# Slot budget of the feed-forward phase: staging of the Strassen-style half-block sums and of the hidden blocks that follow the first four

A Trainium2 kernel in Tile, reviewed for correctness before it was run.

## The reference

~~~python
import math
import jax
import jax.numpy as jnp
from jax import lax
import numpy as np
D_MODEL = 1024
BATCH = 1
SEQ = 512
DEPTH = 2
EPS = 1e-6
ROPE_THETA = 500000.0
Q_BLOCK = 128
D_FF = 2816
NEG_BIG = -1e30
FORCE_SCORE = 1e9
A_HEADS = 6
A_Q_RANK = 192
A_KV_RANK = 128
A_NOPE = 64
A_ROPE = 32
A_V = 64
B_HEADS = 6
B_KV_GROUPS = 2
B_HPG = B_HEADS // B_KV_GROUPS
B_DH = 64
B_ROT = B_DH // 4
CMP_LEN = 32
CMP_STRIDE = 16
SLC_LEN = 64
SLC_TOPN = 16
WINDOW = 512
C_HEADS = 4
C_DH = 32
C_ROT = C_DH // 4
MIX_WIDTH = A_HEADS * A_V + B_HEADS * B_DH + C_HEADS * 2 * C_DH
A_COLS = A_Q_RANK + A_KV_RANK + A_ROPE
B_COLS = B_HEADS * B_DH + 6 * B_KV_GROUPS * B_DH + 3 * B_HEADS
C_COLS = 3 * C_HEADS * 2 * C_DH
IN_COLS = A_COLS + B_COLS + C_COLS
kernel_name = 'hybrid_mla_nsa_diffattn_macaron'
def rmsnorm(x, g):
    xf = x.astype(jnp.float32)
    y = xf * lax.rsqrt(jnp.mean(xf * xf, axis=-1, keepdims=True) + EPS)
    return (y * g.astype(jnp.float32)).astype(x.dtype)
def rope_tables(positions, rot_dim):
    inv_freq = 1.0 / (ROPE_THETA ** (jnp.arange(0, rot_dim, 2, dtype=jnp.float32) / rot_dim))
    ang = positions.astype(jnp.float32)[..., None] * inv_freq
    return (jnp.cos(ang), jnp.sin(ang))
def apply_rope(x, cs):
    cos, sin = cs
    B, T, r2 = cos.shape
    shape = (B,) + (1,) * (x.ndim - 3) + (T, r2)
    cos = cos.reshape(shape)
    sin = sin.reshape(shape)
    xf = x.astype(jnp.float32)
    x1, x2 = xf[..., :r2], xf[..., r2:]
    return jnp.concatenate([x1 * cos - x2 * sin, x1 * sin + x2 * cos], axis=-1).astype(x.dtype)
def partial_rope(x, cs):
    r = 2 * cs[0].shape[-1]
    return jnp.concatenate([apply_rope(x[..., :r], cs), x[..., r:]], axis=-1)
def swiglu(x, wg, wu, wd):
    return (jax.nn.silu(x @ wg) * (x @ wu)) @ wd
def causal_block_attention(q, k, v, scale):
    B, H, T, dk = q.shape
    nb = T // Q_BLOCK
    q_blocks = jnp.moveaxis(q.reshape(B, H, nb, Q_BLOCK, dk), 2, 0)
    kpos = jnp.arange(T)
    def one_block(args):
        qi, i = args
        s = jnp.einsum('bhqd,bhkd->bhqk', qi, k, preferred_element_type=jnp.float32) * scale
        qpos = i * Q_BLOCK + jnp.arange(Q_BLOCK)
        s = jnp.where(kpos[None, :] <= qpos[:, None], s, -jnp.inf)
        p = jax.nn.softmax(s, axis=-1)
        return jnp.einsum('bhqk,bhkd->bhqd', p.astype(v.dtype), v)
    o = lax.map(one_block, (q_blocks, jnp.arange(nb)))
    return jnp.moveaxis(o, 0, 2).reshape(B, H, T, v.shape[-1])
def mla_mixer(h, cs_a, q_norm, kv_norm, w_uq, w_ukv):
    B, T, _ = h.shape
    c_q, c_kv, k_pe = jnp.split(h, [A_Q_RANK, A_Q_RANK + A_KV_RANK], axis=-1)
    q = (rmsnorm(c_q, q_norm) @ w_uq).reshape(B, T, A_HEADS, A_NOPE + A_ROPE).transpose(0, 2, 1, 3)
    kv = (rmsnorm(c_kv, kv_norm) @ w_ukv).reshape(B, T, A_HEADS, A_NOPE + A_V).transpose(0, 2, 1, 3)
    q = jnp.concatenate([q[..., :A_NOPE], apply_rope(q[..., A_NOPE:], cs_a)], axis=-1)
    k_pe = apply_rope(k_pe[:, None], cs_a)
    k = jnp.concatenate([kv[..., :A_NOPE], jnp.broadcast_to(k_pe, (B, A_HEADS, T, A_ROPE))], axis=-1)
    v = kv[..., A_NOPE:]
    o = causal_block_attention(q, k, v, (A_NOPE + A_ROPE) ** -0.5)
    return o.transpose(0, 2, 1, 3).reshape(B, T, A_HEADS * A_V)
def nsa_mixer(h, cs_b, pe_k, pe_v, phi_k1, phi_k2, phi_v1, phi_v2):
    B, T, _ = h.shape
    G, Hg, DH = B_KV_GROUPS, B_HPG, B_DH
    qw, kvw = B_HEADS * DH, G * DH
    offs = [qw + j * kvw for j in range(7)]
    q, kc, vc, ks, vs, kw, vw, gate_logits = jnp.split(h, offs, axis=-1)
    def split_kv(t):
        return t.reshape(B, T, G, DH).transpose(0, 2, 1, 3)
    q = partial_rope(q.reshape(B, T, G, Hg, DH).transpose(0, 2, 3, 1, 4), cs_b)
    kc, ks, kw = [partial_rope(split_kv(t), cs_b) for t in (kc, ks, kw)]
    vc, vs, vw = [split_kv(t) for t in (vc, vs, vw)]
    scale = DH ** -0.5
    tpos = jnp.arange(T)
    nb = T // Q_BLOCK
    n_cmp = (T - CMP_LEN) // CMP_STRIDE + 1
    cmp_idx = jnp.arange(n_cmp)[:, None] * CMP_STRIDE + jnp.arange(CMP_LEN)[None, :]
    def compress(t, pe, w1, w2):
        blk = (t[:, :, cmp_idx] + pe).reshape(B, G, n_cmp, CMP_LEN * DH)
        return jax.nn.silu(blk @ w1) @ w2
    k_cmp = compress(kc, pe_k, phi_k1, phi_k2)
    v_cmp = compress(vc, pe_v, phi_v1, phi_v2)
    s_cmp = jnp.einsum('bghtd,bgcd->bghtc', q, k_cmp, preferred_element_type=jnp.float32) * scale
    cmp_mask = cmp_idx[:, -1][None, :] <= tpos[:, None]
    p_cmp = jax.nn.softmax(jnp.where(cmp_mask, s_cmp, NEG_BIG), axis=-1) * cmp_mask
    o_cmp = jnp.einsum('bghtc,bgcd->bghtd', p_cmp.astype(v_cmp.dtype), v_cmp)
    n_slc = T // SLC_LEN
    top_n = min(SLC_TOPN, n_slc)
    blk_start = jnp.arange(n_slc) * SLC_LEN
    overlap = ((cmp_idx[:, 0][:, None] < blk_start[None, :] + SLC_LEN)
               & (cmp_idx[:, -1][:, None] >= blk_start[None, :])).astype(jnp.float32)
    imp = jnp.einsum('bghtc,cm->bgtm', p_cmp, overlap)
    cur = (tpos // SLC_LEN)[:, None]
    m = jnp.arange(n_slc)[None, :]
    forced = (m == 0) | (m == cur) | (m == cur - 1)
    score = jnp.where(forced, FORCE_SCORE, jnp.where(m <= cur, imp, -1.0))
    sel = lax.top_k(score, top_n)[1]
    ks_blk = ks.reshape(B, G, n_slc, SLC_LEN, DH)
    vs_blk = vs.reshape(B, G, n_slc, SLC_LEN, DH)
    q_blocks = jnp.moveaxis(q.reshape(B, G, Hg, nb, Q_BLOCK, DH), 3, 0)
    sel_blocks = jnp.moveaxis(sel.reshape(B, G, nb, Q_BLOCK, top_n), 2, 0)
    gather_blocks = jax.vmap(jax.vmap(lambda blocks, ids: blocks[ids]))
    def slc_block(args):
        qi, si, i = args
        kg = gather_blocks(ks_blk, si).reshape(B, G, Q_BLOCK, top_n * SLC_LEN, DH)
        vg = gather_blocks(vs_blk, si).reshape(B, G, Q_BLOCK, top_n * SLC_LEN, DH)
        kpos = (si[..., None] * SLC_LEN + jnp.arange(SLC_LEN)).reshape(B, G, Q_BLOCK, top_n * SLC_LEN)
        qpos = i * Q_BLOCK + jnp.arange(Q_BLOCK)
        valid = kpos <= qpos[:, None]
        s = jnp.einsum('bghqd,bgqkd->bghqk', qi, kg, preferred_element_type=jnp.float32) * scale
        p = jax.nn.softmax(jnp.where(valid[:, :, None], s, -jnp.inf), axis=-1)
        return jnp.einsum('bghqk,bgqkd->bghqd', p.astype(vg.dtype), vg)
    o_slc = lax.map(slc_block, (q_blocks, sel_blocks, jnp.arange(nb)))
    o_slc = jnp.moveaxis(o_slc, 0, 3).reshape(B, G, Hg, T, DH)
    kw_pad = jnp.pad(kw, ((0, 0), (0, 0), (WINDOW, 0), (0, 0)))
    vw_pad = jnp.pad(vw, ((0, 0), (0, 0), (WINDOW, 0), (0, 0)))
    band = jnp.arange(nb)[:, None] * Q_BLOCK + jnp.arange(WINDOW + Q_BLOCK)[None, :]
    kband = kw_pad[:, :, band]
    vband = vw_pad[:, :, band]
    kpos_w = band - WINDOW
    qpos_w = tpos.reshape(nb, Q_BLOCK)
    dist = qpos_w[:, :, None] - kpos_w[:, None, :]
    wmask = (dist >= 0) & (dist < WINDOW) & (kpos_w[:, None, :] >= 0)
    qwb = q.reshape(B, G, Hg, nb, Q_BLOCK, DH)
    s_w = jnp.einsum('bghnqd,bgnkd->bghnqk', qwb, kband, preferred_element_type=jnp.float32) * scale
    p_w = jax.nn.softmax(jnp.where(wmask, s_w, -jnp.inf), axis=-1)
    o_win = jnp.einsum('bghnqk,bgnkd->bghnqd', p_w.astype(vband.dtype), vband).reshape(B, G, Hg, T, DH)
    g = jax.nn.sigmoid(gate_logits.astype(jnp.float32)).reshape(B, T, G, Hg, 3)
    g = g.transpose(0, 2, 3, 1, 4).astype(q.dtype)
    o = g[..., 0:1] * o_cmp + g[..., 1:2] * o_slc + g[..., 2:3] * o_win
    return o.transpose(0, 3, 1, 2, 4).reshape(B, T, B_HEADS * DH)
def diff_mixer(h, cs_c, lq1, lk1, lq2, lk2, sub_norm, layer_idx):
    B, T, _ = h.shape
    q, k, v = jnp.split(h, 3, axis=-1)
    q = partial_rope(q.reshape(B, T, C_HEADS, 2, C_DH).transpose(0, 2, 3, 1, 4), cs_c)
    k = partial_rope(k.reshape(B, T, C_HEADS, 2, C_DH).transpose(0, 2, 3, 1, 4), cs_c)
    v = v.reshape(B, T, C_HEADS, 2 * C_DH).transpose(0, 2, 1, 3)
    lam_init = 0.8 - 0.6 * math.exp(-0.3 * layer_idx)
    f32 = jnp.float32
    lam = (jnp.exp(jnp.sum(lq1.astype(f32) * lk1.astype(f32)))
           - jnp.exp(jnp.sum(lq2.astype(f32) * lk2.astype(f32))) + lam_init)
    scale = C_DH ** -0.5
    o1 = causal_block_attention(q[:, :, 0], k[:, :, 0], v, scale)
    o2 = causal_block_attention(q[:, :, 1], k[:, :, 1], v, scale)
    o = o1.astype(f32) - lam * o2.astype(f32)
    o = (rmsnorm(o, sub_norm) * (1.0 - lam_init)).astype(h.dtype)
    return o.transpose(0, 2, 1, 3).reshape(B, T, C_HEADS * 2 * C_DH)
def setup_inputs(seed: int = 0) -> dict:
    key = jax.random.key(seed)
    keys = iter(jax.random.split(key, 40))
    f32 = jnp.float32
    L = DEPTH
    def nrm(shape, fan_in):
        return jax.random.normal(next(keys), shape, f32) * (fan_in ** -0.5)
    def gain(shape):
        return 1.0 + 0.02 * jax.random.normal(next(keys), shape, f32)
    def small(shape, s):
        return s * jax.random.normal(next(keys), shape, f32)
    x = jax.random.normal(next(keys), (BATCH, SEQ, D_MODEL), f32)
    offset = jax.random.randint(next(keys), (BATCH, 1), 0, 1024, dtype=jnp.int32)
    positions = offset + jnp.arange(SEQ, dtype=jnp.int32)[None, :]
    return {
        'x': x,
        'positions': positions,
        'ffn1_norm': gain((L, D_MODEL)),
        'ffn1_wg': nrm((L, D_MODEL, D_FF), D_MODEL),
        'ffn1_wu': nrm((L, D_MODEL, D_FF), D_MODEL),
        'ffn1_wd': nrm((L, D_FF, D_MODEL), D_FF),
        'mix_norm': gain((L, D_MODEL)),
        'w_in': nrm((L, D_MODEL, IN_COLS), D_MODEL),
        'mla_q_norm': gain((L, A_Q_RANK)),
        'mla_kv_norm': gain((L, A_KV_RANK)),
        'mla_w_uq': nrm((L, A_Q_RANK, A_HEADS * (A_NOPE + A_ROPE)), A_Q_RANK),
        'mla_w_ukv': nrm((L, A_KV_RANK, A_HEADS * (A_NOPE + A_V)), A_KV_RANK),
        'nsa_pe_k': small((L, CMP_LEN, B_DH), 0.1),
        'nsa_pe_v': small((L, CMP_LEN, B_DH), 0.1),
        'nsa_phi_k1': nrm((L, CMP_LEN * B_DH, B_DH), CMP_LEN * B_DH),
        'nsa_phi_k2': nrm((L, B_DH, B_DH), B_DH),
        'nsa_phi_v1': nrm((L, CMP_LEN * B_DH, B_DH), CMP_LEN * B_DH),
        'nsa_phi_v2': nrm((L, B_DH, B_DH), B_DH),
        'diff_lq1': small((L, C_DH), 0.1),
        'diff_lk1': small((L, C_DH), 0.1),
        'diff_lq2': small((L, C_DH), 0.1),
        'diff_lk2': small((L, C_DH), 0.1),
        'diff_sub_norm': gain((L, 2 * C_DH)),
        'w_out': nrm((L, MIX_WIDTH, D_MODEL), MIX_WIDTH),
        'ffn2_norm': gain((L, D_MODEL)),
        'ffn2_wg': nrm((L, D_MODEL, D_FF), D_MODEL),
        'ffn2_wu': nrm((L, D_MODEL, D_FF), D_MODEL),
        'ffn2_wd': nrm((L, D_FF, D_MODEL), D_FF),
        'final_norm': gain((D_MODEL,)),
    }
def reference(x, positions, ffn1_norm, ffn1_wg, ffn1_wu, ffn1_wd, mix_norm, w_in,
              mla_q_norm, mla_kv_norm, mla_w_uq, mla_w_ukv,
              nsa_pe_k, nsa_pe_v, nsa_phi_k1, nsa_phi_k2, nsa_phi_v1, nsa_phi_v2,
              diff_lq1, diff_lk1, diff_lq2, diff_lk2, diff_sub_norm, w_out,
              ffn2_norm, ffn2_wg, ffn2_wu, ffn2_wd, final_norm):
    cs_a = rope_tables(positions, A_ROPE)
    cs_b = rope_tables(positions, B_ROT)
    cs_c = rope_tables(positions, C_ROT)
    for l in range(DEPTH):
        x = x + 0.5 * swiglu(rmsnorm(x, ffn1_norm[l]), ffn1_wg[l], ffn1_wu[l], ffn1_wd[l])
        h = rmsnorm(x, mix_norm[l]) @ w_in[l]
        h_a, h_b, h_c = jnp.split(h, [A_COLS, A_COLS + B_COLS], axis=-1)
        o_a = mla_mixer(h_a, cs_a, mla_q_norm[l], mla_kv_norm[l], mla_w_uq[l], mla_w_ukv[l])
        o_b = nsa_mixer(h_b, cs_b, nsa_pe_k[l], nsa_pe_v[l], nsa_phi_k1[l], nsa_phi_k2[l],
                        nsa_phi_v1[l], nsa_phi_v2[l])
        o_c = diff_mixer(h_c, cs_c, diff_lq1[l], diff_lk1[l], diff_lq2[l], diff_lk2[l],
                         diff_sub_norm[l], l)
        o = jnp.concatenate([o_a, o_b, o_c], axis=-1)
        x = x + o @ w_out[l]
        x = x + 0.5 * swiglu(rmsnorm(x, ffn2_norm[l]), ffn2_wg[l], ffn2_wu[l], ffn2_wd[l])
    return rmsnorm(x, final_norm)
_drawn_inputs = setup_inputs
def setup_inputs(seed=0):
    import zlib
    import numpy as np
    out = dict(_drawn_inputs(seed))
    spreads = {}
    factors = {'ffn1_norm': 4.273,
     'mix_norm': 3.075,
     'mla_q_norm': 8.0,
     'mla_kv_norm': 8.0,
     'nsa_pe_k': 8.0,
     'diff_lk2': 3.669,
     'diff_sub_norm': 6.188,
     'ffn2_norm': 5.467,
     'final_norm': 7.457,
     'nsa_pe_v': 4.557,
     'diff_lq1': 3.217}
    for name, (base, spread) in spreads.items():
        noise = np.random.default_rng([zlib.crc32(name.encode()), seed]).standard_normal(out[name].shape)
        drawn = base * np.exp(spread * noise) if base else spread * noise
        out[name] = jnp.asarray(drawn.astype(out[name].dtype))
    for name, factor in factors.items():
        out[name] = (out[name] * factor).astype(out[name].dtype)
    return out
~~~

## The kernel before

This version deadlocked:

~~~text
DeadlockException: Deadlock detected!
Tile cz_825_5244 (needed by I-5245, InstMemset from kernel.py::809) is waiting for a slot of tag 'cz' of pool 'sp' (bufs=1); all of that tag's slots are held by cz_778_5035.
Tile vca_2415_15429 (needed by I-15430, InstMemset from kernel.py::838) is waiting for a slot of tag 'vca' of pool 'sp' (bufs=1); all of that tag's slots are held by vca_861_5424.
Tile pe_2282_14809 (needed by I-14810, InstDMACopy from kernel.py::782) is waiting for a slot of tag 'pe' of pool 'sp' (bufs=1); all of that tag's slots are held by pe_794_5095.
Tile peh_795_5097 (needed by I-5098, InstTensorCopy from kernel.py::114) is waiting for a slot of tag 'peh' of pool 'sp' (bufs=1); all of that tag's slots are held by peh_729_4806.
Tile xin_367_2903 (needed by I-2904, InstDMACopy from kernel.py::107) is waiting for a slot of tag 'xin' of pool 'tp' (bufs=2); all of that tag's slots are held by xin_337_2666, xin_348_2758.
Tile qk_93_592 (needed by I-593, InstTensorTensor from kernel.py::284) is waiting for a slot of tag 'qk' of pool 'bp' (bufs=8); all of that tag's slots are held by qk_49_332, qk_50_335, qk_51_336, qk_64_421, qk_65_424, qk_66_425, qk_89_582, qk_90_585.
Tile raw_146_1039 (needed by I-1041, InstDMACopy from kernel.py::311) is waiting for a slot of tag 'raw' of pool 'wp' (bufs=4); all of that tag's slots are held by raw_119_796, raw_120_797, raw_132_917, raw_133_918.
[cut]
~~~

Parts that the change does not touch are left out, as marked.

~~~python
import math
from itertools import islice
from contextlib import ExitStack
import concourse.bass as bass
import concourse.tile as tile
from concourse import mybir
from concourse._compat import with_exitstack
F32 = mybir.dt.float32
F32R = mybir.dt.float32r
BF16 = mybir.dt.bfloat16
I32 = mybir.dt.int32
AF = mybir.ActivationFunctionType
ALU = mybir.AluOpType
AX = mybir.AxisListType
P = 128
T = 512
NT = T // P
D = 1024
KD = D // P
DFF = 2816
KF = DFF // P
L = 2
EPS = 1e-6
NB = 16
WPAD = 2 * (T + 32)
A_SCALE = 96.0 ** -0.5
B_SCALE = 64.0 ** -0.5
C_SCALE = 32.0 ** -0.5
INV_A = [float.fromhex(v) for v in (
# ... lines 30 to 33 left out
INV_B = [float.fromhex(v) for v in (
    "0x1.0000000000000p+0", "0x1.8d27600000000p-3", "0x1.3411900000000p-5", "0x1.ddee9e0000000p-8",
    "0x1.72ba420000000p-10", "0x1.1f91f00000000p-12", "0x1.be21880000000p-15", "0x1.5a0f4e0000000p-17")]
INV_C = [float.fromhex(v) for v in (
    "0x1.0000000000000p+0", "0x1.3411900000000p-5", "0x1.72ba420000000p-10", "0x1.be21880000000p-15")]
T_POS = [(0, 0), (1, 0), (2, 0), (1, 384)]
C_ID, C_ONE, C_BLK, C_MSK, C_CM, C_C01, C_FRQ, C_SGN, C_END = 0, 128, 256, 384, 512, 640, 768, 771, 774
PLAN = [
# ... lines 42 to 50 left out
    ("a5", "a4", "f.bf..bb.fb....b..", "v16 pc v32 vx out"),
    ("b00", "a5", "f..bf...bf.b...b.b.", "o8 pt"),
    ("b01", "b00", "f..bf..bf.b..b..b.", "o8"),
    ("b10", "b01", "f..bf...bf.b...b.b.", "o8"),
# ... lines 55 to 65 left out
SPARE = ('an', 'h6', 'h9', 'ho3', 'ho4', 'hq0', 'hq1', 'hq2', 'hq3', 'w0', 'w2', 'w3', 'w7')
NROW = 2
NSTD = 5
RAWS, WHLS = 4, 4
HALF = T // 2
@with_exitstack
def tile_hybrid_trunk(ctx: ExitStack, tc: tile.TileContext, I, out, dbg=None):
    nc = tc.nc
    pe, ve, sc, gp, sy = nc.tensor, nc.vector, nc.scalar, nc.gpsimd, nc.sync
    cp = ctx.enter_context(tc.tile_pool(name="cp", bufs=1))
    wp = ctx.enter_context(tc.tile_pool(name="wp", bufs=1))
    bp = ctx.enter_context(tc.tile_pool(name="bp", bufs=1))
    tp = ctx.enter_context(tc.tile_pool(name="tp", bufs=1))
    sp = ctx.enter_context(tc.tile_pool(name="sp", bufs=1))
    pp = ctx.enter_context(tc.tile_pool(name="pp", bufs=1, space=bass.MemoryType.PSUM))
    dp = ctx.enter_context(tc.tile_pool(name="dp", bufs=1, space=bass.MemoryType.DRAM))
    uid = [0]
    def nm(s):
        uid[0] += 1
        return f"{s}_{uid[0]}"
    BANKS = {"m": 3, "s": 2, "t": 2, "o": 1}
    ALL = "mstmstmo"
    turn = [0]
    def psum(tags, shape=(P, T)):
        turn[0] += 1
        tag = tags[turn[0] % len(tags)]
        return pp.tile(list(shape), F32, tag=tag, name=nm("ps" + tag), bufs=BANKS[tag])
    def btile(dt=F32R, shape=(P, 2, T)):
        return bp.tile(list(shape), dt, tag="b", name=nm("b"), bufs=NB)
    PAIRS = {"qk": 8, "pt": 4}
    def pair(tag, dt=F32R):
        return bp.tile([P, 2, T], dt, tag=tag, name=nm(tag), bufs=PAIRS[tag])
    def tmp(dt=F32, shape=(P, T)):
        return tp.tile(list(shape), dt, tag="t", name=nm("t"), bufs=6)
    def wide():
        return tp.tile([P, 1280], F32, tag="pn", name=nm("pn"), bufs=4)
    def two():
        w = wide()
        return w[:, 0:T], w[:, T:2 * T]
    def loaded(src):
        t = tp.tile([P, T], F32, tag="xin", name=nm("xin"), bufs=2)
        sy.dma_start(t, src)
        return t
    def small(shape, tag, dt=F32, bufs=2):
        return sp.tile(list(shape), dt, tag=tag, name=nm(tag), bufs=bufs)
    def f32(ap):
        return ap.bitcast(F32) if ap.dtype == F32R else ap
    def split(src, hi, lo, scale=None, eng=ve):
        high = sc.copy(hi, src) if scale is None else sc.mul(hi, src, scale)
        if scale is None:
            eng.tensor_tensor(lo, src, f32(hi), op=ALU.subtract)
# ... lines 117 to 119 left out
    def weight_tiles():
        return (wp.tile([P, 8 * P], F32, tag="raw", name=nm("raw"), bufs=RAWS),
                wp.tile([P, 2, WPAD], F32R, tag="whl", name=nm("whl"), bufs=WHLS))
    def weights(src, rows=P, cols=8 * P, eng=gp):
        raw, hl = weight_tiles()
        sy.dma_start(raw[:rows, :cols], src)
        split(raw[:rows, :cols], hl[:rows, 0, :cols], hl[:rows, 1, :cols], eng=eng)
        return hl
    def move(dst, src):
        return sy.dma_start(f32(dst), f32(src))
    PASS = ((0, 0), (0, 1), (1, 0))
# ... lines 131 to 137 left out
        sc.activation(y, ps, AF.Ln, bias=epst, scale=mul)
        sc.activation(ms, ps, AF.Identity, bias=epst, scale=mul)
        sc.activation(y, y, AF.Exp, scale=-0.5)
        gp.tensor_tensor(r, y, y, op=ALU.mult)
        gp.tensor_tensor(r, r, ms, op=ALU.mult)
        sc.activation(r, r, AF.Identity, bias=halft, scale=-0.5)
        gp.tensor_tensor(r, r, y, op=ALU.mult)
        return r
    def rsqrt(ps, mul, r):
        n = ps.shape[1]
        ms, y = tmp()[:, :n], tmp()[:, :n]
        sc.activation(y, ps, AF.Ln, bias=epst, scale=mul)
        ve.tensor_scalar(ms, ps, mul, EPS, op0=ALU.mult, op1=ALU.add)
        sc.activation(y, y, AF.Exp, scale=-0.5)
        ve.scalar_tensor_tensor(r, y, -0.5, y, op0=ALU.mult, op1=ALU.mult)
        ve.tensor_tensor(r, r, ms, op=ALU.mult)
        ve.scalar_tensor_tensor(r, r, 1.5, y, op0=ALU.add, op1=ALU.mult)
        return r
    sc.preload_act_table_set("natural_log_exp_and_others")
    gains = cp.tile([P, 3 * L + 1, KD], F32, name="gains")
    sy.dma_start(gains, I["gains"])
    x0 = [t[:, j] for t in [btile(F32) for _ in range(KD // 2)] for j in range(2)]
    w0 = [weight_tiles() for _ in range(2)]
    H = 4 * P
    for p in range(2):
        for m in range(4 * p, 4 * p + 4):
            sy.dma_start(x0[m], I["xT"][:, m])
            if m % 4 == 0:
                for j in range(2):
                    sy.dma_start(w0[j][0][:, p * H:(p + 1) * H], I["ffn1_gu"][0, 0, j, :, p * H:(p + 1) * H])
    zero = cp.tile([P, T], BF16, name="zero")
    gp.memset(zero, 0.0)
    pz = psum("m")
    for _ in range(10):
        pe.matmul(pz, zero[:, :P], zero, start=True, stop=True)
    cst = cp.tile([P, C_END], F32, name="cst")
    sy.dma_start(cst, I["consts"])
    ident = cst[:, C_ID:C_ID + P]
    ones = cst[:, C_ONE:C_ONE + P]
    blk = cst[:, C_BLK:C_BLK + P]
    cmask = cst[:, C_CM:C_CM + P].rearrange("p (i c) -> p i c", i=NT)
    c01 = cst[:, C_C01:C_C01 + P].rearrange("p (i c) -> p i c", i=NT)
    idb = cp.tile([P, P], BF16, name="idb")
    mskb = cp.tile([P, 2 * P], BF16, name="mskb")
    gp.tensor_copy(idb, ident)
    for j in range(2):
        gp.tensor_copy(mskb[:, j * P:(j + 1) * P], cst[:, C_MSK:C_MSK + P])
    epst = cp.tile([P, 1], F32, name="epst")
    gp.memset(epst, EPS)
    halft = cp.tile([P, 1], F32, name="halft")
    gp.memset(halft, 1.5)
    xs = [I["xT"]]
    POOLED = (1, 3, 6)
    class Normed:
        def __init__(self, gi, final=False):
            self.gi, self.final, self.hl, self.acc = gi, final, [], None
            if xs[-1] is not I["xT"] or gi:
                xs.append(dp.tile([P, KD, T], F32, name=nm("xs")))
            self.keep = xs[-1]
        def take(self, m, x, eng=sc):
            if self.keep is not I["xT"] and not self.final:
                sy.dma_start(self.keep[:, m], x)
            if not self.final:
                t = btile()
                self.high = split(x, t[:, 0], t[:, 1], gains[:, self.gi, m:m + 1])
                self.hl.append(t)
            sq = tmp()
            if eng is sc:
                sc.activation(sq, x, AF.Square)
                if self.final and m in POOLED:
                    gp.tensor_scalar(x, x, gains[:, self.gi, m:m + 1], None, op0=ALU.mult)
            else:
                eng.tensor_tensor(sq, x, x, op=ALU.mult)
            if self.acc is not None:
                gp.tensor_tensor(sq, sq, self.acc, op=ALU.add)
            self.acc = sq
        def place(self, m):
            if not self.final:
                return tmp()
            if m % 2 == 0:
                self.pair = btile(F32)
            self.hl.append(self.pair[:, m % 2])
            return self.hl[-1]
        def begin(self, part):
            self.sum = psum(ALL)[:, part]
            pe.matmul(self.sum, ones, self.acc[:, part], start=True, stop=False)
        def end(self, x, part):
            n = part.stop - part.start
            sq = tmp()[:, part]
            sc.activation(sq, x[:, part], AF.Square)
            pe.matmul(self.sum, ones, sq, start=False, stop=True)
            rs = rsqrt(self.sum, 1.0 / D, small([P, T], "rstd")[:, part])
            for m in range(0, KD, 2):
                o = wide()[:, :2 * n].rearrange("p (m t) -> p m t", m=2)
                for j in range(2):
                    if m + j in POOLED:
                        gp.tensor_tensor(o[:, j], self.hl[m + j][:, part], rs, op=ALU.mult)
                    else:
                        ve.scalar_tensor_tensor(o[:, j], self.hl[m + j][:, part], gains[:, self.gi, m + j:m + j + 1], rs, op0=ALU.mult, op1=ALU.mult)
                sy.dma_start(out[:, m:m + 2, part], o)
        def total(self, product, tags="o"):
            self.sum = psum(tags)
            product(self.sum, ones, self.acc, start=True, stop=True)
    tabs = dp.tile([3, 2, P, T], F32, name="tabs")
    def rotary():
        pos_i = tmp(I32)
        sy.dma_start(pos_i, I["positions"].broadcast_to([P, T]))
        pos = tmp()
        ve.tensor_copy(pos, pos_i)
        c1 = 6.28125
        c2 = float.fromhex("0x1.fb4p-10")
        c3 = 2 * math.pi - c1 - c2
        for g in range(3):
            n, r = two()
            ve.tensor_scalar(r, pos, cst[:, C_FRQ + g:C_FRQ + g + 1], None, op0=ALU.mult)
            ve.tensor_scalar(n, r, 1.0 / (2 * math.pi), 12582912.0, op0=ALU.mult, op1=ALU.add)
            ve.tensor_scalar(n, n, -12582912.0, None, op0=ALU.add)
            for c in (c1, c2, c3):
                ve.scalar_tensor_tensor(r, n, -c, r, op0=ALU.mult, op1=ALU.add)
            ve.tensor_scalar(r, r, 3.1415925, -3.1415925, op0=ALU.min, op1=ALU.max)
            s, h = two()
            sc.activation(s, r, AF.Sin)
            sc.activation(h, r, AF.Sin, scale=0.5)
            ve.tensor_scalar(s, s, cst[:, C_SGN + g:C_SGN + g + 1], None, op0=ALU.mult)
            ve.tensor_tensor(h, h, h, op=ALU.mult)
            ve.tensor_scalar(h, h, -2.0, 1.0, op0=ALU.mult, op1=ALU.add)
            sy.dma_start(tabs[g, 0], h)
            sy.dma_start(tabs[g, 1], s)
    last_silu = [None]
    def halves_of(src):
        n = src.shape[1]
        hl = wp.tile([P, 2, WPAD], F32R, tag="whl", name=nm("whl"), bufs=WHLS)
        split(src, hl[:, 0, :n], hl[:, 1, :n])
        return hl
    class Quarters:
        def __init__(self, xn, rs):
            self.xn, self.rs = xn, rs
            self.b11 = [btile(shape=(P, 2, 2, HALF)) for _ in range(2)]
            self.b2, self.th, self.tl = [], [], []
        def build(self, j):
            xq = pair("qk", F32)
            for i in range(2):
                k = j + 4 * i
                ve.scalar_tensor_tensor(xq[:, i], loaded(self.xn.keep[:, k]), gains[:, self.xn.gi, k:k + 1], self.rs, op0=ALU.mult, op1=ALU.mult)
            b11, b12, b21, b22 = (xq[:, i, h * HALF:(h + 1) * HALF] for i in range(2) for h in range(2))
            t = bp.tile([P, 4, HALF], F32, tag="qk", name=nm("qk"), bufs=PAIRS["qk"])
            ve.tensor_tensor(t[:, 0], b11, b12, op=ALU.subtract)
            ve.scalar_tensor_tensor(t[:, 1], b22, -1.0, t[:, 0], op0=ALU.mult, op1=ALU.subtract)
            ve.tensor_tensor(t[:, 2], b12, b22, op=ALU.subtract)
            ve.tensor_tensor(t[:, 3], b21, t[:, 1], op=ALU.add)
            o = self.b11[j // 2]
            split(b11, o[:, 0, j % 2], o[:, 1, j % 2])
            b2 = pair("qk") if j < 2 else btile()
            split(xq[:, 1], b2[:, 0], b2[:, 1])
            self.b2.append(b2)
            th, tl = ((bp.tile([P, 4, HALF], F32R, tag="qk", name=nm("qk"), bufs=PAIRS["qk"]) for _ in range(2)) if j < 2 else
                      (btile(shape=(P, 4, HALF)) for _ in range(2)))
            split(t, th, tl)
            self.th.append(th)
            self.tl.append(tl)
        def first(self, j, b):
            return self.b11[j // 2][:, b, j % 2]
        def low(self, h):
            return lambda j, b: self.b2[j][:, b, h * HALF:(h + 1) * HALF]
        def sum(self, n):
            return lambda j, b: (self.tl if b else self.th)[j][:, n]
    def product(ps, w, c0, x, first, last):
        for j in range(4):
            for i, (a, b) in enumerate(PASS):
                mm(ps, w[:, a, c0 + j * P:c0 + (j + 1) * P], x(j, b), start=first and i == j == 0, stop=last and j == 3 and i == 2,
                   skip_group_check=not first)
    def gate_up(wgu, l, f, xq):
        rg, ru = (wp.tile([P, 8 * P], F32, tag="raw", name=nm("raw"), bufs=RAWS) for _ in range(2))
        sy.dma_start(rg, wgu[l, f, 0])
        sy.dma_start(ru, wgu[l, f, 1])
        H = 4 * P
        a11, a12, a21, a22 = rg[:, :H], rg[:, H:], ru[:, :H], ru[:, H:]
        st = wide()[:, :2 * H]
        s2, s3 = st[:, :H], st[:, H:]
        w1 = halves_of(rg)
        ve.tensor_tensor(s3, a11, a21, op=ALU.add)
        ve.tensor_tensor(a21, a21, a22, op=ALU.add)
        ve.tensor_tensor(s2, a21, a11, op=ALU.add)
        w2 = halves_of(st)
        w3 = halves_of(ru)
        ve.tensor_tensor(a12, a12, s2, op=ALU.add)
        w4 = halves_of(a12)
        v1, v2, v3 = (psum(ALL)[:, :HALF] for _ in range(3))
        t1, t2 = tmp(), tmp()
        x1, q, r, w = t1[:, :HALF], t1[:, HALF:], t2[:, :HALF], t2[:, HALF:]
        g, u = two()
        product(v1, w1, 0, xq.first, True, True)
        sc.copy(x1, v1)
        product(v3, w1, H, xq.low(0), True, True)
        ve.tensor_tensor(g[:, :HALF], v3, x1, op=ALU.add)
        product(v1, w2, 0, xq.sum(1), False, True)
        sc.copy(q, v1)
        product(v2, w2, H, xq.sum(2), True, True)
        sc.copy(w, v2)
        product(v1, w3, 0, xq.sum(0), False, True)
        sc.copy(r, v1)
        ve.tensor_tensor(u[:, HALF:], w, r, op=ALU.subtract)
        product(v2, w3, H, xq.sum(3), False, True)
        ve.tensor_tensor(u[:, :HALF], v2, q, op=ALU.subtract)
        product(v1, w4, 0, xq.low(1), False, True)
        sc.activation(g[:, :HALF], g[:, :HALF], AF.Silu)
        last_silu[0] = sc.activation(g[:, HALF:], v1, AF.Silu)
        return g, u
    def ffn(l, xn, wgu, wd, nxt, hook=None, begin=None):
        rs = None
        hs, late = [], []
        n_std = NSTD + (1 if begin else 0)
        for f in range(KF):
            if f >= n_std:
                g, u = gate_up(wgu, l, f, xq)
                if len(late) % 2 == 0:
                    hp = pair("qk", F32) if len(late) < 4 else btile(F32)
                h = hp[:, len(late) % 2]
                late.append(h)
                gp.tensor_tensor(h, u, g, op=ALU.mult)
                continue
            pss = []
            for j in range(2):
                if f == 0 and begin:
                    pss = begin(xn, psum(ALL), psum(ALL))
                    break
                w = weights(wgu[l, f, j], eng=ve)
                pj = psum(ALL)
                mm3(pj, [((lambda a, k=k: w[:, a, k * P:(k + 1) * P]), (lambda b, k=k: xn.hl[k][:, b])) for k in range(KD)])
                pss.append(pj)
            if rs is None:
                xn.total(pe.matmul, ALL)
                rs = rsqrt(xn.sum, 1.0 / D, small([P, T], "rstd"))
                xq = Quarters(xn, rs)
            g, u = two()
            ve.tensor_tensor(g, pss[0], rs, op=ALU.mult)
            last_silu[0] = sc.activation(g, g, AF.Silu)
            ve.tensor_tensor(u, pss[1], rs, op=ALU.mult)
            gp.tensor_tensor(u, u, g, op=ALU.mult)
            ht = pair("pt") if f < 4 else pair("qk")
            split(u, ht[:, 0], ht[:, 1])
            hs.append(ht)
            if f >= n_std - 5 and f < n_std - 1:
                xq.build(f - n_std + 5)
        for h in late:
            ht = pair("qk") if len(hs) % 3 == 2 else btile()
            split(h, ht[:, 0], ht[:, 1])
            hs.append(ht)
        if nxt.final:
            with tc.issue_after(last_silu[0].ins):
                sc.preload_act_table_set("natural_log_exp_and_others")
        for m in range(KD):
            if m == 2 and hook:
                hook()
            x = loaded(xn.keep[:, m])
            xo = nxt.place(m)
            ends = nxt.final and m == KD - 1
            ws = []
            for part in (slice(0, T // 2), slice(T // 2, T)) if ends else (slice(0, T),):
                py = psum(ALL)[:, part]
                for c0 in range(0, KF, 8):
                    n = min(8, KF - c0)
                    if c0 // 8 == len(ws):
                        ws.append(weights(wd[l, m, :, c0 * P:(c0 + n) * P], cols=n * P, eng=ve))
                    w = ws[c0 // 8]
                    mm3(py, [((lambda a, k=k: w[:, a, k * P:(k + 1) * P]),
                              (lambda b, k=k: hs[c0 + k][:, b, part])) for k in range(n)],
                        first=c0 == 0, last=c0 + n == KF)
                if ends:
                    nxt.begin(part)
                ve.scalar_tensor_tensor(xo[:, part], py, 0.5, x[:, part], op0=ALU.mult, op1=ALU.add)
                if ends:
                    nxt.end(xo, part)
            if not ends:
                nxt.take(m, xo)
    def begin(xn, *pss):
        for k in range(KD):
            xn.take(k, x0[k], gp)
            for j in range(2):
                raw, hl = w0[j]
                if k % 4 == 0:
                    c = slice(k * P, k * P + H)
                    with tc.issue_after(xn.high.ins):
                        split(raw[:, c], hl[:, 0, c], hl[:, 1, c])
                mm3(pss[j], [((lambda a: hl[:, a, k * P:(k + 1) * P]), (lambda b: xn.hl[k][:, b]))], k == 0, k == KD - 1)
        return pss
    SWAP16 = [(i + 16) % 32 for i in range(32)]
    SWAP8 = [i + 8 if i < 8 else i - 8 if i < 16 else i for i in range(32)]
    SWAP4 = [i + 4 if i < 4 else i - 4 if i < 8 else i for i in range(32)]
    def rope(src, cos, sin, swap, r0=0, r1=P, eng=gp):
        t, sw = tmp()[r0:r1], tmp()[r0:r1]
        ve.stream_shuffle(sw, src, swap)
        ve.tensor_tensor(t, src, cos[r0:r1], op=ALU.mult)
        eng.tensor_tensor(sw, sw, sin[r0:r1], op=ALU.mult)
        eng.tensor_tensor(t, t, sw, op=ALU.add)
        return t
    def tables(g, by):
        t = btile(F32)
        for j in range(2):
            gp.tensor_tensor(t[:, j], loaded(tabs[g, j]), by, op=ALU.mult)
        return t[:, 0], t[:, 1]
    def mm(*args, **kw):
        return tc.keep_in_program_order(pe.matmul(*args, **kw))
    def mm3y(ps, pairs):
        n = len(pairs)
        for k, (w, x) in enumerate(pairs):
            for j, (a, b) in enumerate(PASS):
                mm(ps, w(a), x(b), start=k == j == 0, stop=k == n - 1 and j == 2)
                yield
    def turn_tile(dst, src, idn):
        return tc.keep_in_program_order(pe.transpose(dst, src, idn))
    def scores(passes, out):
        w = wide()
        pn = [w[:, 0:128], w[:, 128:384], w[:, 384:768], w[:, 768:1280]]
        sm = small([P, NT], "sm", bufs=4)
        for tiles in ((1, 0), (2,), (3,)):
            bank = psum("s")
            m = P * len(tiles)
            part, c = {}, 0
            for i in tiles:
                n = (i + 1) * P
                part[i] = bank[:, c:c + n]
                for j, (q, k) in enumerate(passes):
                    mm(part[i], q[:, i * P:n], k[:, :n], start=i == tiles[0] and j == 0, stop=False, skip_group_check=True)
                c += n
            d = tiles[0] * P
            mm(bank[:, d:d + m], idb, mskb[:, :m], start=False, stop=True, skip_group_check=True)
            for i in tiles:
                nmx = small([P, 1], "nmx", bufs=8)
                ve.reduce_max(nmx, part[i], axis=AX.X, negate=True)
                sc.activation(pn[i], part[i], AF.Exp, bias=nmx, accum_out=sm[:, i:i + 1])
            if tiles[0] == NT - 1:
                out += [pn, sm]
            yield
    def turned(pn, pt):
        for b in range(3):
            bank = psum("t")
            for j in range(NT):
                bb, c = T_POS[j]
                if bb != b:
                    continue
                for i in range(j, NT):
                    o = c + (i - j) * P
                    turn_tile(bank[:, o:o + P], pn[i][:, j * P:(j + 1) * P], ident)
            n = 2 * P if b == 2 else T
            t = pair("pt") if b < 2 else tp.tile([P, 2, 2 * P], F32R, tag="pt2", name=nm("pt2"), bufs=2)
            split(bank[:, :n], t[:, 0, :n], t[:, 1, :n])
            pt.append(t)
            yield
    def weigh(po, pt, v, first, last):
        for j in range(NT):
            b, c = T_POS[j]
            ph, pl = (pt[b][:, k, c:c + T - j * P] for k in range(2))
            mm(po[:, j * P:], v[:, j], ph, start=first and j == 0, stop=False, skip_group_check=True)
            mm(po[:64, j * P:], v[:, j, 0:64], pl, start=False, stop=last and j == NT - 1, skip_group_check=True)
            if j == 0:
                yield
        yield
    def fold(po, dst):
        sc.copy(dst, po[64:128])
        ve.tensor_tensor(dst, po[0:64], dst, op=ALU.add)
    def scale_rows(pn, f):
        for i in range(NT):
            if i < NROW:
                sc.mul(pn[i], pn[i], f[:, i:i + 1])
            else:
                ve.tensor_scalar(pn[i], pn[i], f[:, i:i + 1], None, op0=ALU.mult)
    def period(front, back, items, order):
        n = sum(k * c for k, _, c in items)
        queue = [(g, c) for _, g, c in items]
        done, dots = 0, 0
        def work(upto):
            nonlocal done
            while queue and (done < upto or queue[0][1] == 0):
                if next(queue[0][0], queue) is queue:
                    queue.pop(0)
                else:
                    done += queue[0][1]
        total = order.count(".")
        for c in order:
            if c == ".":
                dots += 1
                work(n * dots / total)
            elif c == "f" and front:
                next(front, None)
            elif c == "b" and back:
                next(back, None)
# ... lines 525 to 530 left out
    def mix(l, xn, nxt):
# ... lines 532 to 535 left out
        S = {}
        ot = [None] * 8
        def norm():
            xn.total(mm)
            with tc.issue_after(table_set.ins):
                rs.append(rsqrt(xn.sum, 1.0 / D, small([P, T], "rstd")))
        def norm_token():
            ps = psum("t")
# ... lines 544 to 546 left out
            ve.tensor_copy(rn, ps[:, :P].rearrange("p (i c) -> p i c", i=NT)[:, :, 0])
            rs.append(rn)
        def project(c, done, eng=gp):
            w = weights(I["w_in"][l, c], eng=ve if "w%d" % c in SPARE else eng)
# ... lines 551 to 553 left out
        def project2(c0, c1):
            cs = []
            for c in (c0, c1):
                w = weights(I["w_in"][l, c], eng=ve)
                cs.append((c, w, psum("m")))
            for part in (range(KD - 1), range(KD - 1, KD)):
                for c, w, pj in cs:
# ... lines 561 to 572 left out
        def halves(t, scale=None, eng=ve):
            hl = btile()
            n = t.shape[0]
            split(t, hl[:n, 0], hl[:n, 1], scale, eng)
            return hl
        def park(t):
            d = dp.tile([P] + list(t.shape[1:]), F32, name=nm("park"))
            sy.dma_start(d, f32(t))
            return d
        def values(w2, key, eng=gp):
            w = [weights(w2[l, p], eng=eng) for p in range(2)]
            v = S[key] = [btile(shape=(P, NT, 2, P)) for _ in range(2)]
            for i in range(NT):
# ... lines 586 to 590 left out
                if i % 2:
                    for j in (i - 1, i):
                        for c in range(2):
                            src = pj[:, (j % 2 * 2 + c) * P:(j % 2 * 2 + c + 1) * P].rearrange("p (h d) -> p h d", h=2)
                            split(src, v[c][:, j, :, 0:64], v[c][:, j, :, 64:128], rs[1][:, j:j + 1])
        def gathered(po, n, s):
            if s == 0:
# ... lines 598 to 622 left out
        def c_load(h):
            a, s = h // 2, h % 2
            qk = S["cqk", h] = [pair("qk"), pair("qk")]
            for c in range(2):
                src = S[12 + 2 * c + a][64 * s:64 * s + 64].rearrange("(m r) j n -> j r m n", m=2)
                for j in range(3):
                    move(qk[c][32 * j:32 * j + 32], src[PASS[j][1 - c]])
        def c_front(h):
            qk = S["cqk", h]
            pns = []
            for m in range(2):
                o = []
                yield from scores([(qk[0][:96, m], qk[1][:96, m])], o)
                ve.reciprocal(o[1], o[1])
                pns.append(o)
            (p1, s1), (p2, s2) = pns
            ve.tensor_scalar(s2, s2, S["nlam"], None, op0=ALU.mult)
# ... lines 640 to 643 left out
        def c_back(h):
            a, s = h // 2, h % 2
            pt = []
            yield from turned(S["c", h], pt)
            po = psum("o")
            yield from weigh(po, pt, S["cv"][a][:, :, s], True, True)
            if s == 0:
                S["of"] = tmp()
# ... lines 652 to 669 left out
        def a_query1(pj):
# ... lines 671 to 676 left out
            kp = rope(t[64:96], loaded(tabs[0, 0]), loaded(tabs[0, 1]), SWAP16, 64, 96)
            split(kp, ca1[64:96, 0], ca1[64:96, 1])
        def a_norm():
            pq = psum("t")
# ... lines 681 to 714 left out
        def a_values(a):
            ca2, w, n = S["ca2"], a_weights(a), a + 1
            v = S["av", a] = bp.tile([P, NT, 2, P], F32R, tag="qk", name=nm("qk"), bufs=PAIRS["qk"])
            vs = [v]
            if a:
                S["av", 2] = btile(shape=(P, NT, 2, P))
                vs.append(S["av", 2])
            for i in range(NT):
                if i * n % NT == 0:
# ... lines 724 to 726 left out
                if (i + 1) * n % NT == 0:
                    t = NT // n
                    p5 = pj.rearrange("p (i a h d) -> p i a h d", i=t, a=n, h=2)
                    for j, v in enumerate(vs):
                        split(p5[:, :, j], v[:, i + 1 - t:i + 1, :, 0:64], v[:, i + 1 - t:i + 1, :, 64:128])
        def a_keys(a):
            ca1, ca2, w = S["ca1"], S["ca2"], a_weights(a)
            pk = psum("m")
            yield from mm3y(pk, [((lambda c: w[:, c, 384:512]), (lambda b: ca2[:, b]))])
            for j in range(2):
                k = S["ak", 2 * a + j] = pair("qk")
                split(pk[64 * j:64 * j + 64], k[0:64, 0], k[0:64, 1])
                move(k[64:96], ca1[64:96])
        def a_query(h):
            a, s = h // 2, h % 2
            w, ca0, ca1, ta = a_weights(a), S["ca0"], S["ca1"], S["ta"]
            q = S["aq", h] = pair("qk")
            pj = psum("m")
            yield from mm3y(pj[:96], [((lambda c: w[:, c, 96 * s:96 * s + 96]), (lambda b: ca0[:, b])),
# ... lines 746 to 750 left out
            gp.tensor_tensor(t[64:96], t[64:96], sw[64:96], op=ALU.add)
            split(t[:96], q[:96, 0], q[:96, 1], eng=gp if "hq%d" % h in SPARE else ve)
        def a_front(h):
            q, k = S["aq", h], S["ak", h]
# ... lines 755 to 759 left out
        def a_back(h):
            a, s = h // 2, h % 2
            pt = []
            yield from turned(S["a", h][0], pt)
            po = psum("o")
            yield from weigh(po, pt, S["av", a][:, :, s], True, True)
            gathered(po, 2 + a, s)
            if s == 1 and a < 2:
# ... lines 768 to 778 left out
        def compress(n):
            d, phi, pe_t = (S["b", 8], I["phi_k1"], I["pe_k"]) if n == "k" else (S["b", 9], I["phi_v1"], I["pe_v"])
            pt = small([64, 32], "pe", bufs=1)
            sy.dma_start(pt, pe_t[l])
            ph = small([64, 2, 32], "peh", F32R, bufs=1)
            split(pt, ph[:, 0], ph[:, 1])
            xt = wp.tile([P, 2, WPAD], F32R, tag="whl", name=nm("whl"), bufs=WHLS)
            k = xt.rearrange("p j (g n) -> p j g n", g=2)
# ... lines 787 to 797 left out
            y = S["y", n] = small([68, P], "cy", bufs=1)
            sc.copy(y, pj[:68, :P])
        def compressed(n):
            pj = psum("m")
            turn_tile(pj[:, :68], S["y", n], ident[:68, :68])
            p3 = pj[:, :68].rearrange("p (g n) -> p g n", g=2)
            y1 = small([64, 2, 34], "y1", bufs=1)
            sc.copy(y1, p3[64:128])
            bias = small([64, 1], "cb")
            ve.tensor_tensor(bias, p3[0:64, 0, 32:33], y1[:, 0, 33:34], op=ALU.add)
# ... lines 808 to 815 left out
            zh = S["z", n] = small([64, 2, 64], "czh", F32R)
            split(z.rearrange("p g c -> p (g c)"), zh[:, 0], zh[:, 1])
            yield
        def b_queries(i):
            q = pair("qk")
            src = S["b", 3 + i].rearrange("(s d) j n -> j d s n", s=2)
            for j in range(2):
                move(q[64 * j:64 * j + 64], src[j])
            S["q", 2 * i], S["q", 2 * i + 1] = q[:, 0], q[:, 1]
        def compressed0():
# ... lines 826 to 829 left out
            kc = S["kc"] = small([P, 2, 2, 32], "kc", F32R, bufs=1)
            split(pj[:, :64].rearrange("p (g c) -> p g c", g=2), kc[:, :, 0], kc[:, :, 1])
            pj = psum("m")
            for g in range(2):
                yield from mm3y(pj[:32, 64 * g:64 * g + 64], [((lambda a: zv[:, a, 32 * g:32 * g + 32]), (lambda b: p2h[:64, b, 128:192]))])
            vc = small([32, 2, P], "vc", F32R, bufs=1)
            split(pj[:32, :P].rearrange("p (g d) -> p g d", g=2), vc[:, :, 0:64], vc[:, :, 64:128])
            vca = S["vca"] = small([P, 6, P], "vca", F32R, bufs=1)
            gp.memset(f32(vca), 0.0)
# ... lines 839 to 841 left out
        def compressed1():
            kc = S["kc"]
            S["ct"] = []
            for i0 in (0, 2):
                t = tmp()
                S["ct"].append(t)
                t4 = t[:, :384].rearrange("p (i h c) -> p i h c", i=2, h=6)
                for i in range(2):
# ... lines 850 to 865 left out
        def compressed2():
            pca = S["pca"] = [btile(), btile()]
            cb = [psum("t"), psum("t")]
            for i in range(NT):
                t, o, r = S["ct"][i // 2], i * P, i % 2 * 192
                turn_tile(cb[0][:, o:o + P], t[:, r:r + P], ident)
                turn_tile(cb[1][:64, o:o + P], t[:, r + P:r + 192], ident)
            split(cb[0], pca[0][:, 0], pca[0][:, 1])
            split(cb[1][:64], pca[1][:64, 0], pca[1][:64, 1])
            yield
        def b_keys(c, g):
# ... lines 877 to 887 left out
        def b_back(h, c):
            g, s = h // 3, h % 2
            pt = []
            yield from turned(S["b", h, c][0], pt)
            if c == 0:
                S["po"] = psum("o")
            po = S["po"]
            yield from weigh(po, pt, S["bv"][c][:, :, g], c == 0, False)
            if c == 1:
                n = P if h < 4 else 64
# ... lines 898 to 932 left out
        V = values(I["w_vb"], "bv", ve if "wv" in SPARE else gp)
        O = (st for m in range(KD) for st in out_part(m, 0))
        ITEMS = {
# ... lines 936 to 939 left out
            "phk": lambda: (24, compress("k"), 0.5), "phv": lambda: (24, compress("v"), 0.5), "fk": lambda: (1, compressed("k"), 0.5), "fv": lambda: (1, compressed("v"), 0.5), "kv": lambda: (9, compressed0(), 0.5),
            "pc": lambda: (24, compressed1(), 0.5), "pt": lambda: (1, compressed2(), 2), "o": lambda n: (n, islice(O, n)),
            "cl": lambda h: (0, do(c_load, h)), "bq": lambda i: (0, do(b_queries, i)), "bk": lambda c, g: (0, do(b_keys, c, g)),
            "out": lambda: (0, do(out_init)),
        }
        for front, back, order, items in PLAN:
            run = lambda f, t: f and {"c": c_front, "a": a_front, "b": b_front, "C": c_back, "A": a_back, "B": b_back}[t](*map(int, f[1:]))
            todo = []
            for it in items.split():
                name = it.rstrip("0123456789")
                arg = it[len(name):]
                todo.append((*ITEMS[name](*(map(int, arg) if name == "bk" else [int(arg)] if arg else [])), 1)[:3])
            period(front and run(front, front[0]), back and run(back, back[0].upper()), todo, order)
        for _ in O:
# ... lines 954 to 995 left out
def _lay(inputs):
# ... lines 997 to 1007 left out
    B, C = 352, 352 + 1170
# ... lines 1009 to 1040 left out
def kernel(**inputs):
    import numpy as _np
    import concourse.bacc as _bacc
    import concourse.tile as _tile
    from concourse import mybir as _mybir
    from concourse.bass_utils import run_bass_kernel_spmd as _run
    nc = _bacc.Bacc("TRN2", target_bir_lowering=False, num_devices=1, dynamic_dma_scratch_size=1024)
    arrays, args = {}, {}
    for name, a in _lay(inputs).items():
        arrays[f"in_{name}_dram"] = a
        args[name] = nc.dram_tensor(f"in_{name}_dram", a.shape, _mybir.dt.from_np(a.dtype), kind="ExternalInput").ap()
    out = nc.dram_tensor("out_0_dram", (P, KD, T), F32, kind="ExternalOutput").ap()
# ... lines 1053 to 1058 left out
~~~

## The change

The feed-forward phase runs its first few hidden blocks as plain split products and the rest as a seven-product block scheme, with operands prepared by `Quarters.build`. The change lowers the demand on the eight-slot `qk` tag. The temporary sums `t` move to the `wide()` tiles. Plain blocks from index 4 on are kept as one fp32 half-tile in `late`, two blocks to a `qk` tile, and are split into high and low parts only after the quarters are released.

~~~diff
--- before.py
+++ after.py
@@ -279,9 +279,9 @@
             for i in range(2):
                 k = j + 4 * i
                 ve.scalar_tensor_tensor(xq[:, i], loaded(self.xn.keep[:, k]), gains[:, self.xn.gi, k:k + 1], self.rs, op0=ALU.mult, op1=ALU.mult)
             b11, b12, b21, b22 = (xq[:, i, h * HALF:(h + 1) * HALF] for i in range(2) for h in range(2))
-            t = bp.tile([P, 4, HALF], F32, tag="qk", name=nm("qk"), bufs=PAIRS["qk"])
+            t = wide()[:, :4 * HALF].rearrange("p (n t) -> p n t", n=4)
             ve.tensor_tensor(t[:, 0], b11, b12, op=ALU.subtract)
             ve.scalar_tensor_tensor(t[:, 1], b22, -1.0, t[:, 0], op0=ALU.mult, op1=ALU.subtract)
             ve.tensor_tensor(t[:, 2], b12, b22, op=ALU.subtract)
             ve.tensor_tensor(t[:, 3], b21, t[:, 1], op=ALU.add)
@@ -373,11 +373,17 @@
             ve.tensor_tensor(g, pss[0], rs, op=ALU.mult)
             last_silu[0] = sc.activation(g, g, AF.Silu)
             ve.tensor_tensor(u, pss[1], rs, op=ALU.mult)
             gp.tensor_tensor(u, u, g, op=ALU.mult)
-            ht = pair("pt") if f < 4 else pair("qk")
-            split(u, ht[:, 0], ht[:, 1])
-            hs.append(ht)
+            if f < 4:
+                ht = pair("pt")
+                split(u, ht[:, 0], ht[:, 1])
+                hs.append(ht)
+            else:
+                if f == 4:
+                    hp = pair("qk", F32)
+                late.append(hp[:, f - 4])
+                sc.copy(late[-1], u)
             if f >= n_std - 5 and f < n_std - 1:
                 xq.build(f - n_std + 5)
         for h in late:
             ht = pair("qk") if len(hs) % 3 == 2 else btile()
~~~

## The check

The check is the build for the chip, then a run in the instruction-level simulator with its race detector on. The run must end, and the outputs must be finite and agree with the reference within bounds. The ways it can end:

A. it passes
B. a data race: two accesses to the same memory (SBUF, PSUM or DRAM) that nothing orders, a PSUM bank conflict among them
C. a semaphore race: a wait that different increments can meet, or an increment or clear that is not ordered with a wait and can change what the wait sees
D. deadlock or hang: instructions wait on each other for ever, whether the build finds the cycle, the simulator stops, or the run times out
E. NaN or inf turns up in an output or on the way
F. wrong values: finite, but they differ from the reference by more than the check allows
G. a read of memory that was never written or still holds another tile's data, or an access out of bounds
H. the build refuses the kernel: no space, an operand or instruction that the hardware rules do not allow, or a check of the builder such as low-precision accumulation
I. the chip stops the program with an error

## The review, before the run

**`qk`, 8 slots (the tag that blocked before).**
- After builds 0 and 1, six tiles stay live until the last `gate_up`: `b2`, `th` and `tl`, twice.
- Before, block 4 added a seventh tile, `xq` an eighth and `t` a ninth. The old message shows exactly that, with `qk_93` waiting at line 284.
- Now `t` is in `pn`. In the first FFN (`n_std` = 6), block 4 takes `hp` and then build 3 takes `xq`: 6+1+1 = 8. `xq` is released after its splits, and block 6 takes the second late tile: 6+2 = 8.
- With `n_std` = 5 the builds end at f = 3 and `hp` comes at f = 4, so the peak is again 8.

**Pairing of halves in `late`.**
- For `n_std` = 6, `hp[:, f - 4]` fills both halves, and f = 6 sees `len(late)` = 2 and opens a new tile.
- For `n_std` = 5, f = 4 fills half 0. `gate_up` block 5 sees `len(late)` = 1, makes no new tile and writes `hp[:, 1]` of the same one.
- The 18 late blocks make nine full pairs, so no half is read unwritten. `hs` keeps its order: 0..3, then 4..21.

**`b`, 16 slots.**
- Build phase: 8 `xn.hl` tiles plus 8 quarter tiles (two `b11`; `b2`, `th`, `tl` for j = 2, 3) = 16. The four `x0` tiles of the first FFN have their last reader in `begin`.
- Gate-up phase: 8 quarters plus 7 late pairs = 15.
- Conversion: `len(hs) % 3 == 2` sends 6 blocks to `qk` and 12 to `b`. Late pairs are released as they are converted.
- Down phase, final FFN: 12 plus four `place` pairs = 16, an exact fit.

**Down phase, not final: the place that deserves the least trust.**
- The 12 `hs` tiles live until the m = 7 matmuls, and `take` wants 8 more, so only m = 0..3 get slots.
- The splits for m = 4..7 must wait while later matmuls proceed. Those matmuls need `hs`, weights and PSUM, not the waiting tiles, and PSUM is released once `xo` is written.
- `xo` and `sq` share six `t` slots. The worst case is xo4..xo7 plus two `sq` = 6, which fits. Even a blocked xo7 would not stop the m = 7 matmuls, which release `hs`. There is no cycle, but also no slack.

**`pn`, 4 slots.** Each plain block holds one tile for g/u, and each build one for `t`. `t` is released when `split(t, th, tl)` has its destinations, which the counts above provide. Neither waits on a later `pn` tile.

**Shapes and dtypes.** `wide()[:, :4 * HALF]` is 1024 of 1280 columns, viewed as [P, 4, 256], the shape of `th` and `tl`. `sc.copy(late[-1], u)` is fp32 to fp32, so the split sees the same value as before. No tag grows, so SBUF use is unchanged.

**Block algebra.** With up weights U = (a21, a22), the second row of the scheme is −U. The sums give g = C11 and C12. `w - r` and `v2 - q` give U·x with the right sign. `a12` is overwritten only after `w1` is split from `rg`, and `a21` becomes a21+a22 before `w3`, as intended.

**PSUM.** v1, v2 and v3 are separate tiles. Reads of v1 between accumulating products are ordered by tile dependencies. A later `start=False` adds to written bits; the PSUM page of the Trainium skill says that the hardware allows a synchronised read of a partial sum in the middle of a group, and here each product ends with `stop=True` before its tile is read.

**Races.** The two halves of one `hp` may come from ScalarE and GpSimd, but they are disjoint. Tile orders their readers, and no manual semaphore is touched.

**What stays open.** The old version stopped in the first FFN. The attention phase and its own use of `qk`, `b` and `pt` are therefore unproven in this configuration, and much of that text is omitted. A second slot cycle there is the main risk.

Chances: A 0.65, B 0.03, C 0.01, D 0.19, E 0.01, F 0.05, G 0.02, H 0.04, I 0.00.

Forecast: A

## The result

The version passed the check. It also gave the right result on a Trainium2 chip.

## Why

**The slot that blocked before.** The old message pins the place. Tile names carry a running number from `nm`, so they can be counted back through `build`.
- `qk_49`, `qk_50`, `qk_51` are `b2`, `th`, `tl` of build 0. `qk_64`, `qk_65`, `qk_66` are the same three of build 1.
- `qk_89` is the `ht` of plain block 4 and `qk_90` the `xq` of build 3. Two `xin` tiles follow, and then `qk_93` is `t`, first written at line 284.

All eight holders precede the waiter in code order. The six quarter tiles are read until the last `gate_up`, and block 4's tile until the down phase. `qk_90` feeds the operations that write `t`, so it could not be released first. The other waiters printed have higher numbers than 93, and the passing run shows no separate cycle behind them.

**After the change, `qk` peaks at exactly 8 in the feed-forward phases.** `t = wide()[:, :4 * HALF]` leaves the tag. In the first feed-forward phase (`n_std` = 6), block 4 and build 3 make 6 quarters + `hp` + `xq` = 8. `xq` is released after its splits, and block 6 takes the second late pair, 6 + 2 = 8. From `len(late)` = 4 on, pairs come from `btile`. With `n_std` = 5 the gate-up peak is also 6 + 2.

**Both parts of the change are needed by count (neither alone was run).** With only the second part, block 4 still reaches 6 + 1 + 1 + 1 = 9. With only the first, blocks 4 and 5 hold one `qk` tile each, and the first late pair is the ninth. Its g/u tiles then stay in `pn`, later `gate_up` calls run out of the four `pn` slots, and the quarters are never released.

**Pairing.** `late.append(hp[:, f - 4])` and `if len(late) % 2 == 0` must agree on parity. For `n_std` = 5, block 4 fills half 0, and the `gate_up` of block 5 finds an odd length and takes half 1 of the same `hp`. For `n_std` = 6, the plain loop fills both halves. Had block 4 opened a tile without being appended to `late` in that order, the hidden blocks in `hs` would no longer match the rows of `wd`.

**`b`, 16 slots.** The build phase needs 8 + 2 + 6 = 16. Gate-up needs 8 + 7 = 15. With `hs` starting at 4, `len(hs) % 3 == 2` sends 6 of 18 conversions to `qk` and 12 to `b`, and the conversion itself peaks at 13 in `b`. The final phase adds four `place` pairs, 16 in all.

**Down phase, not final.** Twelve `hs` tiles stay until the m = 7 matmuls, so `take` gets four `b` tiles and the splits of m = 4 to 7 wait. `xo` for those four plus two `sq` fill the six `t` slots. The matmuls need weights split by `sc.copy`, which stands after the waiting `sc.mul` in the code. This works because Tile may order other ready work ahead of an instruction that waits for a slot.

**Values.** `sc.copy(late[-1], u)` is fp32 to fp32, so the later `split(h, ...)` sees the same product as before. The block algebra and the PSUM accumulation are unchanged.

**Not settled.** Much of the attention code is left out, so its slot counts rest only on the pass. How much slack the scheduler had beyond these counts is not shown.

## On a chip

The Trainium skill's page "ScalarE: Activation LUTs" gives the `Exp` table a generation-time error budget of 400 ULP and says to measure if a kernel needs better. The chip run reported here gave the right result, which speaks for that run only.

## The review in hindsight

The forecast was right. The deciding step was reading the old message against the slot counts, "a seventh tile, `xq` an eighth and `t` a ninth", and then recounting both values of `n_std` to 8. The parity check on `hp` closed one new way to get wrong values.

One step was thin. For the non-final down phase the review wrote that "Those matmuls need `hs`, weights and PSUM, not the waiting tiles". The weights come from `weights(wd[...], eng=ve)`, whose high part is an `sc.copy` on the same engine as the waiting `sc.mul` of `take`. The conclusion holds only because ready work may be ordered ahead of an instruction that waits for a slot, and the review did not say so. It also did not count whether either part of the change would have sufficed alone.

## What to carry to other kernels

When a tile moves from a full tag to another, recount both tags at every phase and for every value of the parameter that shifts the phases, here `n_std` 5 and 6. In a deadlock message, find the waiter that comes first in code order and identify each holder by its number; later waiters can be consequences. When work is deferred into paired half-tiles, check the parity at the hand-over between the two loops that fill them.
